# A change to a kernel

A Trainium2 kernel in raw Bass for eight cores. Each change is traced through the code before it is run; then its result is given, and at the end why.

## The inputs

From the reference program:

~~~python
D_MODEL = 1024
BATCH = 1
SEQ = 1024
DEPTH = 2
CHUNK = 64
N_EVEN = (DEPTH + 1) // 2
N_ODD = DEPTH // 2
D_FF = 4 * D_MODEL
RMS_EPS = 1e-6
RET_WIDTH = D_MODEL // 2
RET_HEADS = 4
RET_HEAD_DIM = RET_WIDTH // RET_HEADS
RET_ROPE_BASE = 10000.0
GN_EPS = 1e-5
POOL_WIDTH = D_MODEL - RET_WIDTH
POOL_WINDOWS = (2, 4, 8, 16)
POOL_GROUPS = len(POOL_WINDOWS)
POOL_GROUP_DIM = POOL_WIDTH // POOL_GROUPS
AB_IN_WIDTH = 4 * RET_WIDTH + POOL_WIDTH
AB_OUT_WIDTH = RET_WIDTH + POOL_WIDTH
ATT_HEADS = 16
ATT_HEAD_DIM = D_MODEL // ATT_HEADS
LEFT_CHUNKS = 8
BAND = (LEFT_CHUNKS + 1) * CHUNK
REL_CLIP = 128
N_REL = 2 * REL_CLIP + 1
NEG_INF = -1e30
kernel_name = "hybrid_retention_pool_chunkattn_trunk"
_drawn_inputs = setup_inputs
def setup_inputs(seed: int = 0) -> dict:
    key = jax.random.key(seed)
    ks = jax.random.split(key, 16)
    f32 = jnp.float32
    def nrm(k, shape, scale):
        return jax.random.normal(k, shape, f32) * scale
    return {
        "x": nrm(ks[0], (BATCH, SEQ, D_MODEL), 1.0),
        "mix_norm": 1.0 + nrm(ks[1], (DEPTH, D_MODEL), 0.05),
        "ffn_norm": 1.0 + nrm(ks[2], (DEPTH, D_MODEL), 0.05),
        "w_ffn_in": nrm(ks[3], (DEPTH, D_MODEL, D_FF), D_MODEL ** -0.5),
        "w_ffn_out": nrm(ks[4], (DEPTH, D_FF, D_MODEL), D_FF ** -0.5),
        "ab_w_in": nrm(ks[5], (N_EVEN, D_MODEL, AB_IN_WIDTH), D_MODEL ** -0.5),
        "ab_gn_gain": 1.0 + nrm(ks[6], (N_EVEN, RET_WIDTH), 0.05),
        "ab_w_pool": nrm(ks[7], (N_EVEN, POOL_GROUPS, POOL_GROUP_DIM, POOL_GROUP_DIM), POOL_GROUP_DIM ** -0.5),
        "ab_pool_scale": 1.0 + nrm(ks[8], (N_EVEN, POOL_WIDTH), 0.1),
        "ab_w_out": nrm(ks[9], (N_EVEN, AB_OUT_WIDTH, D_MODEL), AB_OUT_WIDTH ** -0.5),
        "c_w_qkv": nrm(ks[10], (N_ODD, D_MODEL, 3 * D_MODEL), D_MODEL ** -0.5),
        "c_rel_bias": nrm(ks[11], (N_ODD, ATT_HEADS, N_REL), 0.5),
        "c_w_out": nrm(ks[12], (N_ODD, D_MODEL, D_MODEL), D_MODEL ** -0.5),
        "final_norm": 1.0 + nrm(ks[13], (D_MODEL,), 0.05),
    }
def setup_inputs(seed=0):
    import zlib
    import numpy as np
    out = dict(_drawn_inputs(seed))
    spreads = {}
    factors = {'ab_gn_gain': 2.897, 'c_rel_bias': 2.669}
    for name, (base, spread) in spreads.items():
        noise = np.random.default_rng([zlib.crc32(name.encode()), seed]).standard_normal(out[name].shape)
        drawn = base * np.exp(spread * noise) if base else spread * noise
        out[name] = __import__('jax').numpy.asarray(drawn.astype(out[name].dtype))
    for name, factor in factors.items():
        out[name] = (out[name] * factor).astype(out[name].dtype)
    return out
~~~

## The kernel

This version passes the check below. Parts that the changes do not touch are left out, as marked.

~~~python
from contextlib import ExitStack
import concourse.bass as bass
from concourse import mybir
CORES = 8
P = 128
D = 1024
S = 1024
KT = D // P
OWN = S // CORES
CHUNK = 64
BACK = 8 * CHUNK
WIN = BACK + OWN
PRE = S - WIN
WB, PB = WIN // P, PRE // P
HW = WIN // 2
BANK = 512
RET_HEADS = 4
POOL_WINDOWS = (16, 8, 4, 2)
GROUPS = len(POOL_WINDOWS)
HALO = max(POOL_WINDOWS)
EDGE = max(POOL_WINDOWS)
FB = 4
PAIRS = 8
DH = 64
TURNED = ((3, (0, 1)), (5, (2, 3)), (6, (4, 5)), (7, (6,)), (None, (7,)))
TURNED_IN = {g: i for i, (g, _) in enumerate(TURNED)}
OUT1 = [(j, half) for j in range(KT // 2 - 2) for half in (0, 1)] + [
    (j, half) for half in (0, 1) for j in (KT // 2 - 2, KT // 2 - 1)]
RMS_EPS = 1e-6
GN_EPS = 1e-5
MASKED = -1e30
RET_TURN = 5
WARM_UP = 9
KB = PB + WB - 1
U_V0 = 0
U_K0 = U_V0 + KT // 2
U_HEAD = U_K0 + RET_HEADS
U_OUT0 = U_HEAD + 3 * RET_HEADS
U_MLP0 = U_OUT0 + KT
U_K1 = U_MLP0 + 2 * KT * FB
U_VQ = U_K1 + 1
U_K1B = U_VQ + 2 * KT
U_OUT1 = U_K1B + PAIRS - 1
# ... lines 44 to 51 stand in the diff
LAST_PARTS = ((0,), (1, 2))
Y_CUT = 384
AHEAD = 5
IN1 = [(j, p) for js in ((0, 1), *((j,) for j in range(2, 2 * FB))) for ps in ((0, 1), (2, 3)) for j in js for p in ps]
IN1_END = [max(n for n, (i, _) in enumerate(IN1) if i == j) for j in range(2 * FB)]
HIDDEN_TURN, HIDDEN_HI = 4, 5
C_K0 = 0
C_HEAD = C_K0 + RET_HEADS
C_OUT0 = C_HEAD + 3 * RET_HEADS
C_MLP0 = C_OUT0 + KT
C_K1 = C_MLP0 + KT * FB
PAIRS_FB = KT // 2
PRODUCTS = 7 * PAIRS_FB
SUMS = ("M5", "M7", "M6", "M3")
MINUS = ("M6", "M7", "M4")
HALF_SLOTS = 2 * SLOTS
EARLY = HALF_SLOTS - 1
def product_order():
    order = []
    for j in range(PAIRS_FB - 1):
        order += [(j, "M1"), (j, "M5"), (j, "M2")] + [(j - 1, "M4")] * (j > 0) + [(j, "M6"), (j, "M3"), (j, "M7")]
    j = PAIRS_FB - 1
    return order + [(j, "M1"), (j, "M5"), (j - 1, "M4"), (j, "M6"), (j, "M2"), (j, "M7"), (j, "M3"), (j, "M4")]
ORDER = product_order()
AT = {jm: x for x, jm in enumerate(ORDER)}
T_ID = 0
T_GN = T_ID + P
T_PS = T_GN + RET_HEADS
T_CNT = T_PS + GROUPS
T_KD = T_CNT + GROUPS * WB * EDGE
T_ALL = T_KD + RET_HEADS * KB
F32 = mybir.dt.float32
F32R = mybir.dt.float32r
ALU = mybir.AluOpType
ACT = mybir.ActivationFunctionType
AX = mybir.AxisListType
class Chain:
    def __init__(self, eng, sem):
        self.eng, self.sem, self.k = eng, sem, 0
    def link(self, ins):
        ins.then_inc(self.sem, 1)
        self.k += 1
        self.eng.wait_ge(self.sem, self.k)
def is_up(u):
    return U_MLP0 <= u < U_K1 and (u - U_MLP0) // KT % 2 == 0
def whole(n):
    return sum(not is_up(u) for u in range(n))
def places(first, more, skip_up=False):
    free, made, taken, products = [(i, None, N_UNITS) for i in range(first)], first, [], []
    for u in range(N_UNITS):
        if skip_up and is_up(u):
            if (u - U_MLP0) % KT == 0:
                for x in range(0, PRODUCTS, 2):
                    place, before, times = free.pop(0)
                    products += [(2 * place + half, before) for half in (0, 1)]
                    free.append((place, ("product", len(products) - 1), times - 1))
            taken.append((None, None))
            continue
        new = more.get(u, [])
        free = [(made + i, None, times) for i, times in enumerate(new)] + free
        made += len(new)
        place, before, times = free.pop(0)
        taken.append((place, before))
# ... lines 115 to 121 stand in the diff
    return 1 if LAND[u][1] is None else landing(LAND[u][1]) + 1
def halves(x):
    return x.rearrange("p (c n) -> p c n", c=2)
def trunk(nc, weights, x_in, gains_in, small, rot, decay, w_pool, bias_in, gain_in, out):
    with ExitStack() as ctx:
        def sb(name, shape, dt=F32):
            return ctx.enter_context(nc.sbuf_tensor(name, shape, dt))
        def sem(name):
            return ctx.enter_context(nc.semaphore(name))
        def place():
            return (nc.sbuf_base + 31) // 32 * 32
        def alias(name, shape, dt, offset):
            return nc.alloc_sbuf_tensor_at(name, shape, dt, offset=offset)
        x_at = place()
        X = sb("X", [P, KT, WIN])
        g_at = place()
        G_hi = sb("G_hi", [P, KT, HALO + WIN], F32R)
        G_lo = sb("G_lo", [P, KT, HALO + WIN], F32R)
        a_at = place()
        A_hi = sb("A_hi", [P, KT, WIN], F32R)
        A_lo = sb("A_lo", [P, KT, WIN], F32R)
        raw = sb("raw", [P, RAW, D])
        W_hi = sb("W_hi", [P, SLOTS, D], F32R)
        W_lo = sb("W_lo", [P, SLOTS, D], F32R)
        R = sb("R", [P, S])
        T = sb("T", [P, T_ALL])
# ... lines 148 to 154 stand in the diff
        KD = sb("KD", [P, RET_HEADS * KB])
        v_sum = sb("v_sum", [P, (PB + WB) * RET_HEADS])
        row = sb("row", [P, 4 * 2 * PAIRS])
# ... lines 158 to 166 stand in the diff
            return M[:, at:at + n]
        ident = T[:, T_ID:T_ID + P]
        Gp_hi = alias("Gp_hi", [P, KT, PRE], F32R, a_at)
        Gp_lo = alias("Gp_lo", [P, KT, PRE], F32R, a_at + 4 * KT * PRE)
        Xf = X[:, :, :].rearrange("p k n -> p (k n)")
        V0 = [Xf[:, BANK * b:BANK * (b + 1)] for b in range(PB + WB)]
        def a_lo(name, k, n):
            return alias(name, [P, n], F32, a_at + 4 * WIN * (KT + k))
        k_tok = a_lo("k_tok", 3, KB * P)
        kp = alias("kp", [P, PRE], F32, a_at + 4 * (WIN * (KT + 3) + KB * P))[:, :]
        state = [a_lo(f"state{h}", k, WB * P) for h, k in enumerate((5, 2, 6, 7))]
        cos, sin = m(0, S), m(1024, S)
        kT = [m(2048 + WIN * h, WIN) for h in range(RET_HEADS)]
        TR = m(4608, S)
        qT, q_dec, gate, sg, O, sq, probs = (m(5632 + WIN * i, WIN) for i in range(7))
        XP = m(5632, KT * PRE).rearrange("p (k n) -> p k n", k=KT)
        dec = m(10112, RET_HEADS * 2 * P)
        HWIN = HALO + WIN
        tok, summed = m(11136, HWIN), [m(11792, HWIN), TR[:, 0:HWIN]]
        pooled_y = m(12448, WIN)
        SQ = [TR, m(11136, S)]
        T_hi = alias("T_hi", [P, 3, PAIRS_FB, HW], F32R, m_at)
        T_lo = alias("T_lo", [P, 3, PAIRS_FB, HW], F32R, m_at + 4 * 3 * PAIRS_FB * HW)
        c_at = 6 * PAIRS_FB * HW
        c1 = [m(c_at + WIN * i, WIN) for i in (0, 1)]
        c2 = [m(c_at + WIN * (2 + i), WIN) for i in (0, 1)]
        SQ1, SS2 = [m(12160 + WIN * i, WIN) for i in (0, 1)], m(0, WIN)
        scaled = [m(c_at + WIN * (4 + i), WIN) for i in (0, 1)]
        diff, diff_g, b22_g, *t_sum = (m(c_at + WIN * 4 + HW * i, HW) for i in range(6))
        V1 = alias("V1", [P, WB, D], F32, a_at)
        ks_at = a_at + 4 * WB * D
        K_s = [[alias(f"K_s{i}{a}", [P, WIN], F32R, ks_at + 4 * WIN * (2 * i + a)) for a in (0, 1)] for i in (0, 1)]
        K_lo = [alias(f"K_lo{i}", [P, WIN], F32R, ks_at + 4 * WIN * (4 + i)) for i in (0, 1)]
        XT = m(0, D)
        Q_s = [alias(f"Q_s{a}", [P, PAIRS, P], F32R, m_at + 4 * (1024 + D * a)) for a in (0, 1)]
        Q_tok = O_tok = m(3072, D)
        AT_hi = alias("AT_hi", [P, KT, P], F32R, m_at + 4 * 4096)
        AT_lo = alias("AT_lo", [P, KT, P], F32R, m_at + 4 * 5120)
        prob = [m(6144 + WIN * i, WIN) for i in (0, 1)] + [
            alias(f"prob{i}", [P, WIN], F32, ks_at + 4 * WIN * (4 + i))[:, :] for i in (2, 3)]
        PT = [m(7424 + WIN * a, WIN) for a in (0, 1)]
        gain_row = m(8704, D)
        K_in = m(9728, WIN)
        bias = [m(10368 + WIN * i, WIN) for i in range(4)] + [Xf[:, D * IN_X:D * IN_X + WIN]]
        NBIAS = len(bias)
        N_hi = alias("N_hi", [P, KT, P], F32R, m_at + 4 * 1024)
        N_lo = alias("N_lo", [P, KT, P], F32R, m_at + 4 * 2048)
        h_relu = [m(6144 + BANK * i, BANK) for i in (0, 1)]
        h_sq = [m(7168 + BANK * i, BANK) for i in (0, 1)]
        Y = m(10752, D)
        XG = m(11776, D)
        XS = [m(9728 + BANK * i, BANK) for i in (0, 1)]
        H_hi = alias("H_hi", [P, KT * FB, P], F32R, g_at)
        H_lo = alias("H_lo", [P, KT * FB, P], F32R, g_at + 4 * KT * FB * P)
        more = [[alias(f"more{i}{lo}", [P, D], F32R, a_at + 4 * D * at) for lo, at in enumerate(pair)]
                for i, pair in enumerate(((WB, WB + 1), (0, 1), (2, 3), (WB + 2, WB + 3), (4, WB + 4)))]
        in_g_hi = alias("in_g_hi", [P, IN_G_SLOTS, D], F32R, g_at)
        in_g_lo = alias("in_g_lo", [P, IN_G_SLOTS, D], F32R, g_at + 4 * IN_G_SLOTS * D)
        in_g = alias("in_g", [P, ONCE + IN_G, D], F32, g_at + 8 * IN_G_SLOTS * D)
        def landed_at(u):
            n = LAND[u][0]
# ... lines 228 to 233 stand in the diff
        def raw_quarter(u, second):
            return landed_at(u).rearrange("p (m two c) -> p two m c", two=2, c=P)[:, second]
        def product_w(x, lo):
            at = BANK * (HALF_SPLIT[x][0] % 2)
            return (W_hi, W_lo)[lo][:, HALF_SPLIT[x][0] // 2, at:at + BANK]
        def blocks4(x):
            return x.rearrange("p (m c) -> p m c", c=P)
        def product_raw(fb, j, name):
            u1, u2 = up_units(fb, j)
            if name == "M5":
                return blocks4(sum5[:, :])
            return raw_quarter(u2 if name in ("M7", "M4") else u1, name in ("M2", "M3", "M4"))
        def up_units(fb, j):
            u = U_MLP0 + 2 * KT * fb + 2 * j
            return u, u + 1
        def up_bank(j, of):
            return ((4, 5, 6), (7, 2, 3))[j % 2][of]
        def up_ps(j, of):
            return PS[:, up_bank(j, of), 0:HW]
        def w_part(u, lo):
            n = SPLIT[u][0]
            if n < SLOTS:
                return (W_hi, W_lo)[lo][:, n, :]
            n -= SLOTS
# ... lines 258 to 264 stand in the diff
        x_again = [sem(f"x_again{i}") for i in (0, 1)]
        const_landed, const_set, rot_landed = sem("const_landed"), sem("const_set"), sem("rot_landed")
        gains_landed, first_landed, first_lo = sem("gains_landed"), sem("first_landed"), sem("first_lo")
        gp_hi, gp_ready = sem("gp_hi"), sem("gp_ready")
        dec_landed, wp_landed = sem("dec_landed"), sem("wp_landed")
        g_hi, g_ready, sq_ready, ss_added = sem("g_hi"), sem("g_ready"), sem("sq_ready"), sem("ss_added")
        stat_done, ss_ready, sd_ready, inv_ready = sem("stat_done"), sem("ss_ready"), sem("sd_ready"), sem("inv_ready")
        spread_done, r_ready = sem("spread_done"), sem("r_ready")
        v_done, v_read = sem("v_done"), sem("v_read")
        k_rot, k_turned, k_decayed = sem("k_rot"), sem("k_turned"), sem("k_decayed")
        state_done, state_ready = sem("state_done"), sem("state_ready")
        q_rot, q_decayed, gate_sg = sem("q_rot"), sem("q_decayed"), sem("gate_sg")
        score_done, p_ready, pv_done = sem("score_done"), sem("p_ready"), sem("pv_done")
        o_squared, gn_sd = sem("o_squared"), sem("gn_sd")
        gn_inv, o_scaled, ret_turned, gn_done = sem("gn_inv"), sem("o_scaled"), sem("ret_turned"), sem("gn_done")
        head_hi, head_ready = sem("head_hi"), sem("head_ready")
        pooled, mix_done, pool_hi, pool_ready = sem("pooled"), sem("mix_done"), sem("pool_hi"), sem("pool_ready")
        a_hi, a_ready = sem("a_hi"), sem("a_ready")
        v1_done, v1_read, q1_read = sem("v1_done"), sem("v1_read"), sem("q1_read")
        q1_turned, qs_hi, qs_ready = sem("q1_turned"), sem("qs_hi"), sem("qs_ready")
        x_turned, xt_copied = sem("x_turned"), sem("xt_copied")
        k1_hi, k1_ready = sem("k1_hi"), sem("k1_ready")
        bias_landed = [sem(f"bias_landed{i}") for i in range(NBIAS)]
        s_done, negm_ready, exp_done, share_ready = sem("s_done"), sem("negm_ready"), sem("exp_done"), sem("share_ready")
        pt_done, pt_ready, o_done, o_ready = sem("pt_done"), sem("pt_ready"), sem("o_done"), sem("o_ready")
        ot_done, at_hi, at_ready = sem("ot_done"), sem("at_hi"), sem("at_ready")
        xt_added, xt_sq, xt_sd, xt_inv, xg_ready = (
            sem("xt_added"), sem("xt_sq"), sem("xt_sd"), sem("xt_inv"), sem("xg_ready"))
        up_hi, up_ready, up_done, up_sum = sem("up_hi"), sem("up_ready"), sem("up_done"), sem("up_sum")
        q_kept, r_kept, u_kept, q_read = sem("q_kept"), sem("r_kept"), sem("u_kept"), sem("q_read")
        c12_made, c22_made, c21_made, x_made = sem("c12_made"), sem("c22_made"), sem("c21_made"), sem("x_made")
        diff_made, first_hi, first_ready = sem("diff_made"), sem("first_hi"), sem("first_ready")
        diff_scaled, b22_scaled, b2_hi, b2_ready = sem("diff_scaled"), sem("b22_scaled"), sem("b2_hi"), sem("b2_ready")
        t_made, t_hi, t2_ready, t3_ready, t4_ready = (
            sem("t_made"), sem("t_hi"), sem("t2_ready"), sem("t3_ready"), sem("t4_ready"))
        n_turned, n_hi, n_ready = sem("n_turned"), sem("n_hi"), sem("n_ready")
        h_relued, h_squared, h_turned = sem("h_relued"), sem("h_squared"), sem("h_turned")
        h_hi, h_ready = sem("h_hi"), sem("h_ready")
        gain_landed, out_landed = sem("gain_landed"), sem("out_landed")
        y_ready = [sem("y_ready0"), sem("y_ready1")]
        dve_step, act_step = sem("dve_step"), sem("act_step")
        block = ctx.enter_context(nc.Block())
        def pair_of(c):
            return 2 * (c % 2)
        def window_of(c):
            return PS[:, pair_of(c):pair_of(c) + 2, 0:HW]
        def value_bank(half, b):
            return ((2, 3, 4, 0, 1), (5, 2, 3, 4, 0))[half][b]
        V1_UNITS = [(U_VQ + KT * half + 2 * j, half, j) for half in (0, 1) for j in range(KT // 2)]
        def o_ps(n):
            return PS[:, 5, HW:HW + DH] if n % 2 == 0 else PS[:, 7, P:P + DH] if n < 2 * PAIRS - 3 else PS[:, 3, 0:DH]
        def ot_ps(i):
            pairs = TURNED[i][1]
            return PS[:, 4 if i == len(TURNED) - 1 else 2, 0:P * len(pairs)], slice(pairs[0], pairs[-1] + 1)
        def turned_at(k):
            return PS[:, (2, 3, 6, 7)[k % 4], P * (k // 4):P * (k // 4 + 1)]
        PT_PS = PSf[:, 6 * BANK:6 * BANK + WIN]
        @block.sync
        def _(sp):
            def unit(u):
                place, before = LAND[u]
                if before is not None and is_up(before):
                    fb, n = divmod(before - U_MLP0, 2 * KT)
                    sp.wait_ge(up_ready, PRODUCTS * fb + AT[n // 2, ("M3", "M4")[n % 2]] + 1)
                elif before is not None:
                    sp.wait_ge(w_lo, whole(before + 1))
                elif u >= U_IN_G:
# ... lines 332 to 337 stand in the diff
                    sp.dma_start(raw[:, 0, 0:BANK], weights[0, :, 0:BANK]).then_inc(first_landed, 16)
                sp.dma_start(XP[:, k, :], x_in[k, :, 0:PRE]).then_inc(xp_landed[k], 16)
                sp.dma_start(X[:, k, :], x_in[k, :, PRE:S]).then_inc(x_landed[k], 16)
                if k == 0:
                    sp.dma_start(raw[:, 0, BANK:D], weights[0, :, BANK:D]).then_inc(raw_landed[0], 16)
                elif k % 2 == 0:
                    unit(k // 2)
            for u in range(KT // 2, N_UNITS):
                unit(u)
            for half, cols in enumerate((slice(0, Y_CUT), slice(Y_CUT, D))):
                sp.wait_ge(y_ready[half], 1)
                sp.dma_start(out[:, cols], Y[:, cols]).then_inc(out_landed, 16)
            sp.wait_ge(out_landed, 32)
        @block.gpsimd
        def _(pool):
# ... lines 353 to 359 stand in the diff
                pool.dma_start(X[:, k, :], x_in[k, :, PRE:S]).then_inc(x_again[k // 4], 16)
            pool.wait_ge(r_ready, 3)
            for n in range(2 * PAIRS):
                if n >= NBIAS:
                    pool.wait_ge(negm_ready, n - NBIAS + 1)
                elif n == NBIAS - 1:
                    pool.wait_ge(xt_copied, 2)
                pool.dma_start(bias[n % NBIAS], bias_in[n]).then_inc(bias_landed[n % NBIAS], 16)
                if n == NBIAS - 1:
                    pool.dma_start(gain_row, gain_in).then_inc(gain_landed, 16)
        @block.tensor
        def _(pe):
            def passes(u, hi, lo):
                return (w_part(u, 0), hi), (w_part(u, 0), lo), (w_part(u, 1), hi)
            def col_unit(u, c, hi, lo, first=HALO, width=HW, order=range(KT), ready=None, before={}, prior=False):
                pe.wait_ge(w_lo, whole(u + 1))
                if c < 2:
                    pe.wait_ge(v_read, 5 + c)
                else:
                    pe.wait_ge(unit_read, c - 1)
                for n, k in enumerate(order):
                    if n in before:
                        before[n]()
                    if ready is not None:
                        pe.wait_ge(*ready(k))
                    for i, (w, x) in enumerate(passes(u, hi, lo)):
                        for half in (0, 1):
                            last = pe.matmul(PS[:, pair_of(c) + half, 0:width], w[:, P * k:P * (k + 1)],
                                             x[:, k, first + width * half:first + width * (half + 1)],
                                             start=(n == 0 and i == 0), stop=(n == KT - 1 and i == 2))
                        if prior:
                            x = Gp_hi if x is hi else Gp_lo
                            last = pe.matmul(PS[:, 4 + c % 2, 0:PRE], w[:, P * k:P * (k + 1)], x[:, k, :],
                                             start=(n == 0 and i == 0), stop=(n == KT - 1 and i == 2))
                last.then_inc(unit_done, 1)
            def row_tile(to, u, kk, hi, lo, start, stop):
                cols = slice(BANK * kk, BANK * (kk + 1))
                for i, (x, w) in enumerate(((hi, 0), (lo, 0), (hi, 1))):
                    last = pe.matmul(to, x, w_part(u, w)[:, cols], start=start and i == 0, stop=stop and i == 2)
                return last
            def spread(at, cols):
                for b in range(cols.shape[1]):
                    last = pe.transpose(PSf[:, at + P * b:at + P * (b + 1)], cols[:, b:b + 1].to_broadcast([P, P]), ident)
                return last
            def norm_sums(v, blocks, bank=6):
                pe.wait_ge(ss_added, KT * (v + 1))
                for b in range(blocks):
                    at = bank * BANK + P * b
                    last = pe.transpose(PSf[:, at:at + P], (SS2 if v == 2 else R)[:, P * b:P * (b + 1)], ident)
                last.then_inc(stat_done, 1)
            def norm_spread(v, blocks, bank=6):
                pe.wait_ge(inv_ready, v + 1)
                spread(bank * BANK, R_tok[:, 0:blocks]).then_inc(spread_done, 1)
            def wide(to, w, x):
                for c in range(0, WIN, BANK):
                    n = min(BANK, WIN - c)
                    last = pe.matmul(PSf[:, to * BANK + c:to * BANK + c + n], w, x[:, c:c + n], start=True, stop=True)
                return last
            def turn_keys(h):
                pe.wait_ge(k_rot, h + 1)
                if h:
                    pe.wait_ge(state_ready, h)
                for b in range(KB):
                    of = kp[:, P * b:P * (b + 1)] if b < PB else kT[h][:, P * (b - PB):P * (b - PB + 1)]
                    last = pe.transpose(PSf[:, 6 * BANK + P * b:6 * BANK + P * (b + 1)], of, ident)
                last.then_inc(k_turned, 1)
            def states(h):
                pe.wait_ge(k_decayed, h + 1)
                for b in range(KB):
                    at = 6 * BANK + P * max(0, b - PB + 1)
                    last = pe.matmul(PSf[:, at:at + P], k_tok[:, P * b:P * (b + 1)], V0[b][:, P * h:P * (h + 1)],
                                     start=(b == 0 or b >= PB), stop=(b >= PB - 1))
                last.then_inc(state_done, 1)
            def retention(h):
                def block(x, b):
                    return x[:, P * b:P * (b + 1)]
                pe.wait_ge(q_rot, h + 1)
                if h:
                    pe.wait_ge(gn_done, h)
                for b in range(WB):
# ... lines 440 to 458 left out
            def pool_product(i):
                if i == 0:
                    pe.wait_ge(wp_landed, 16)
                pe.wait_ge(pooled, i + 1)
                wide(6, WP[:, P * i:P * (i + 1)], pooled_y).then_inc(mix_done, 1)
# ... lines 464 to 511 left out
            for n in range(KT):
                col_unit(U_OUT0 + n, C_OUT0 + n, A_hi, A_lo, first=0, order=(0, 1, 2, 4, 5, 6, 3, 7),
                         ready=mixed if n == 0 else None, before={4: lambda: pool_product(GROUPS - 1)} if n == 0 else {})
# ... lines 515 to 533 left out
            for fb in range(FB):
# ... lines 535 to 567 left out
                if fb == 0:
                    pe.wait_ge(r_ready, 2)
# ... lines 570 to 590 left out
            for u, half, j in V1_UNITS:
# ... lines 592 to 608 left out
                if j == 0 and half == 0:
                    pe.wait_ge(r_ready, 3)
# ... lines 611 to 619 left out
            def key_tiles(g, ks):
                u = U_K1B + g - 1
# ... lines 622 to 635 left out
            def out_tile(j, half, kk):
                u, k = U_OUT1 + OUT1.index((j, half)), 2 * j + kk
# ... lines 638 to 656 left out
            def scores1(g, a):
# ... lines 658 to 663 left out
                if g:
# ... lines 665 to 667 left out
                    elif g - 2 in TURNED_IN:
# ... lines 669 to 705 left out
            for g in range(PAIRS):
# ... lines 707 to 723 left out
                elif g < PAIRS - 1:
# ... lines 725 to 776 left out
        def _(act):
# ... lines 778 to 783 left out
            def split_product(x):
# ... lines 785 to 788 left out
                if name == "M1":
                    act.wait_ge(raw_landed[LAND[u1][0]], 16 * landing(u1))
                elif name == "M4":
                    act.wait_ge(raw_landed[LAND[u2][0]], 16 * landing(u2))
                elif name in SUMS:
# ... lines 794 to 796 left out
            def split(u):
                if u >= N_UNITS:
                    return
                act.wait_ge(raw_landed[LAND[u][0]], 16 * landing(u))
# ... lines 801 to 803 left out
                elif u >= U_MORE_SLOTS:
                    act.wait_ge(o_done, 2 * PAIRS)
                elif u >= U_KEYS_SLOT:
                    act.wait_ge(s_done, 2 * PAIRS)
                elif u >= U_IN_G_SLOTS:
                    act.wait_ge(unit_done, whole(U_OUT1))
# ... lines 810 to 814 left out
            def norm_root(v, blocks):
                act.wait_ge(ss_ready, v + 1)
                act.activation(sd_tok[:, 0:blocks], ss_tok[:, 0:blocks], ACT.Sqrt, bias=eps[:, 0:1],
                               scale=1.0 / D).then_inc(sd_ready, 1)
            def norm_factor(v, width, bank=6, func=ACT.Copy):
                act.wait_ge(spread_done, v + 1)
                act.activation(R[:, 0:width], PSf[:, bank * BANK:bank * BANK + width], func).then_inc(r_ready, 1)
# ... lines 822 to 841 left out
            def decay_keys(h):
                act.wait_ge(k_turned, h + 1)
                if h == 0:
                    act.wait_ge(r_ready, 1)
# ... lines 846 to 898 left out
            for k in range(KT):
                ahead(U_OUT0, k)
                if k == 0:
                    pool_split(GROUPS - 1)
# ... lines 903 to 931 left out
            for fb in range(FB):
                for i, (j, name) in enumerate(ORDER):
# ... lines 934 to 953 left out
                    elif i in (PRODUCTS - 4, PRODUCTS - 2):
# ... lines 955 to 994 left out
            act.wait_ge(r_ready, 3)
# ... lines 996 to 1023 left out
            split(U_K1B + 2)
# ... lines 1025 to 1027 left out
            split(U_K1B + 3)
            exp(0)
            exp(1)
            for g in range(PAIRS):
                if g + 2 < PAIRS:
                    keys_hi(g + 2)
                if g + 3 < PAIRS:
# ... lines 1035 to 1037 left out
                    split(U_K1B + g + 4)
# ... lines 1039 to 1041 left out
                else:
                    i = U_OUT1 + 2 + 3 * (g + 3 - PAIRS)
# ... lines 1044 to 1076 left out
            def hidden_hi(j):
                act.wait_ge(h_turned, j + 1)
                act.wait_ge(w_lo, whole(U_IN_G + IN_G + ONCE))
# ... lines 1080 to 1103 left out
            act.activation(fin[:, 4:5], fin[:, 3:4], ACT.Sqrt, bias=eps[:, 0:1], scale=1.0 / D).then_inc(xt_sd, 1)
# ... lines 1105 to 1108 left out
        def _(dve):
            link = Chain(dve, dve_step).link
            def split(u):
                if u >= N_UNITS:
# ... lines 1113 to 1132 left out
            def inverse_root(v, blocks):
# ... lines 1134 to 1136 left out
                dve.wait_ge(r_ready, v + 1)
# ... lines 1138 to 1148 left out
            for k in range(KT):
# ... lines 1150 to 1154 left out
                if k == 0:
                    split_first(1, raw_landed[0], w_lo)
# ... lines 1157 to 1308 left out
            def split_product(x):
# ... lines 1310 to 1316 left out
                if name == "M1":
                    for u in up_units(fb, j):
                        dve.wait_ge(raw_landed[LAND[u][0]], 16 * landing(u))
# ... lines 1320 to 1331 left out
                elif name == "M2":
# ... lines 1333 to 1370 left out
            for k in range(KT):
                ahead(U_OUT0, k)
                if k == 0:
                    pool_low(GROUPS - 1)
# ... lines 1375 to 1387 left out
            for fb in range(FB):
                for i, (j, name) in enumerate(ORDER):
# ... lines 1390 to 1411 left out
                    elif i in (PRODUCTS - 4, PRODUCTS - 2):
# ... lines 1413 to 1421 left out
                for k in range(KT):
                    ahead(u, k)
                    if fb == 0 and k == 0:
                        dve.wait_ge(r_ready, 2)
# ... lines 1426 to 1436 left out
            def keys_in(g):
                dve.wait_ge(unit_done, whole((U_K1 if g == 0 else U_K1B + g - 1) + 1))
# ... lines 1439 to 1494 left out
            split(U_K1B + 2)
# ... lines 1496 to 1498 left out
            split(U_K1B + 3)
# ... lines 1500 to 1502 left out
            for g in range(PAIRS):
# ... lines 1504 to 1511 left out
                if g + 3 < PAIRS:
                    split(U_K1B + g + 4)
# ... lines 1514 to 1517 left out
                if g + 2 == PAIRS:
                    split(U_OUT1 + 4)
# ... lines 1520 to 1522 left out
                else:
                    split(U_OUT1 + {5: 2, 6: 5, 7: 8}[g])
                output(2 * g + 1)
                if PAIRS - 3 <= g < PAIRS - 1:
                    split(U_OUT1 + {5: 3, 6: 6}[g])
            outputs_lo(len(TURNED) - 1)
            def residual(half):
                cols = slice(BANK * half, BANK * (half + 1))
                dve.wait_ge(unit_done, whole(U_OUT1 + OUT1.index((KT // 2 - 1, half)) + 1))
# ... lines 1532 to 1562 left out
            for n in range(2 * KT * FB):
# ... lines 1564 to 1566 left out
                if n == KT * FB + 8:
                    dve.wait_ge(xt_sq, 2)
                    link(dve.tensor_tensor(stat[:, 2:3], stat[:, 0:1], stat[:, 1:2], ALU.add))
                    link(dve.tensor_scalar(stat[:, 2:3], stat[:, 2:3], 1.0 / D, RMS_EPS, ALU.mult, ALU.add))
# ... lines 1571 to 1581 left out
            dve.tensor_scalar(Y[:, Y_CUT:D], XG[:, Y_CUT:D], fin[:, 5:6], None, ALU.mult).then_inc(y_ready[1], 1)
def _col(w):
    return list(w.reshape(KT, P, -1, P).transpose(2, 1, 0, 3).reshape(-1, P, D))
def _rows(w, half):
    return list(w[:, BANK * half:BANK * (half + 1)].reshape(-1, 2, P, BANK).transpose(0, 2, 1, 3).reshape(-1, P, D))
# ... lines 1587 to 1611 left out
def kernel(x, mix_norm, ffn_norm, w_ffn_in, w_ffn_out, ab_w_in, ab_gn_gain, ab_w_pool, ab_pool_scale, ab_w_out,
# ... lines 1613 to 1623 left out
    groups = np.arange(GROUPS)[::-1]
# ... lines 1625 to 1632 left out
    units += _col(ab_w_out[0].reshape(KT, P, D)[made].reshape(D, D))
    for fb in range(FB):
        cols = slice(fb * D, (fb + 1) * D)
        units += _col(w_ffn_in[0][:, cols]) + _col(w_ffn_out[0][cols])
    keys = _col(w_qkv[:, D:2 * D])
    units += keys[:1]
    for half in (0, 1):
        for v, q in zip(_rows(w_qkv[:, 2 * D:], half), _rows(w_qkv[:, :D], half)):
# ... lines 1641 to 1649 left out
    assert len(weights) == N_UNITS
# ... lines 1651 to 1656 left out
    padded = np.concatenate([np.zeros((S - OWN, D), np.float32), x[0]])
    shared = {
# ... lines 1659 to 1661 left out
        "w_pool": ab_w_pool[0][groups].transpose(1, 0, 2).reshape(P, GROUPS * P),
        "gain_in": np.broadcast_to(final_norm, (P, D)),
# ... lines 1664 to 1666 left out
    for core in range(CORES):
        rot, cnt, seen = _core_tables(core)
        small = np.concatenate(
            [np.eye(P, dtype=np.float32)]
            + [ab_gn_gain[0].reshape(RET_HEADS, P).T, ab_pool_scale[0].reshape(GROUPS, P)[groups].T, cnt, key_decay],
# ... lines 1672 to 1680 left out
    names = ("weights", "x_in", "gains_in", "small", "rot", "decay", "w_pool", "bias_in", "gain_in")
    args = [nc.dram_tensor(name, maps[0][name].shape, F32, kind="ExternalInput").ap() for name in names]
    out = nc.dram_tensor("out", (OWN, D), F32, kind="ExternalOutput").ap()
# ... lines 1684 to 1686 left out
~~~

## The check

Each version is built for the chip and then run in the instruction-level simulator with its race detector on. The run must end, and the outputs must be finite and agree with the reference within bounds. A version can fail by a data race, a semaphore race, a deadlock, NaN or inf, wrong values, a read of memory that it has not written, or a refusal by the build. The simulator fills memory that was never written with NaN and refuses most reads of bytes that still belong to an earlier tile.

## Change 1, to the kernel above

~~~diff
--- before.py
+++ after.py
@@ -44,8 +44,8 @@
 U_IN1 = U_OUT1 + KT
 U_BACK1 = U_IN1 + KT * FB
 N_UNITS = U_BACK1 + KT * FB
-RAW, IN_X, IN_G, ONCE = 4, 4, 2, 4
-U_IN_X, U_IN_G = U_K1B + 4, U_OUT1 + 6
+RAW, SPARE, IN_X, IN_G, ONCE = 4, 2, 4, 2, 4
+U_SPARE, U_IN_X, U_IN_G = U_VQ + 4, U_K1B + 4, U_OUT1 + 6
 SLOTS, IN_G_SLOTS, MORE_SLOTS = 3, 2, 4
 U_IN_G_SLOTS, U_KEYS_SLOT, U_MORE_SLOTS = U_OUT1 + 2, U_IN1 + 2, U_IN1 + 3
 PARTS = ((0, BANK), (BANK, BANK // 2), (BANK + BANK // 2, BANK // 2))
@@ -115,7 +115,7 @@
         if times > 1:
             free.append((place, u, times - 1))
     return (taken, products) if skip_up else taken
-LAND = places(RAW, {U_IN_X: IN_X * [N_UNITS], U_IN_G: IN_G * [N_UNITS] + ONCE * [1]})
+LAND = places(RAW, {U_SPARE: SPARE * [N_UNITS], U_IN_X: IN_X * [N_UNITS], U_IN_G: IN_G * [N_UNITS] + ONCE * [1]})
 SPLIT, HALF_SPLIT = places(SLOTS, {U_IN_G_SLOTS: IN_G_SLOTS * [2], U_KEYS_SLOT: [N_UNITS],
                                    U_MORE_SLOTS: MORE_SLOTS * [N_UNITS]}, skip_up=True)
 def landing(u):
@@ -148,7 +148,8 @@
         gains = sb("gains", [P, 4 * KT])
         warm = sb("warm", [P, P])
         eps = sb("eps", [P, 2])
-        WP = sb("WP", [P, GROUPS * P])
+        spare = sb("spare", [P, D])
+        WP, sum5 = spare[:, 0:GROUPS * P], spare[:, D - BANK:D]
         R_tok = sb("R_tok", [P, PB + WB])
         ss_tok = sb("ss_tok", [P, PB + WB])
         sd_tok = sb("sd_tok", [P, PB + WB])
@@ -158,9 +159,8 @@
         stat = sb("stat", [P, 8])
         gn_stat = sb("gn_stat", [P, 3 * WB + 1])
         fin = sb("fin", [P, 8])
-        sum5 = sb("sum5", [P, BANK])
         m_at = place()
-        M = sb("M", [P, 13440])
+        M = sb("M", [P, 13952])
         PS = ctx.enter_context(nc.psum_tensor("PS", [P, 8, BANK], F32))
         PSf = PS[:, :, :].rearrange("p b n -> p (b n)")
         def m(at, n):
@@ -228,6 +228,9 @@
             if n < RAW:
                 return raw[:, n, :]
             n -= RAW
+            if n < SPARE:
+                return (spare[:, :], m(12928, D))[n]
+            n -= SPARE
             if n < IN_X:
                 return Xf[:, D * n:D * (n + 1)]
             return in_g[:, (n - IN_X - IN_G) % (IN_G + ONCE), :]
@@ -258,7 +261,7 @@
             if n < IN_G_SLOTS:
                 return (in_g_hi, in_g_lo)[lo][:, n, :]
             return more[n - IN_G_SLOTS][lo][:, :]
-        raw_landed = [sem(f"raw_landed{i}") for i in range(RAW + IN_X + IN_G + ONCE)]
+        raw_landed = [sem(f"raw_landed{i}") for i in range(RAW + SPARE + IN_X + IN_G + ONCE)]
         w_hi, w_lo, unit_done, unit_read = sem("w_hi"), sem("w_lo"), sem("unit_done"), sem("unit_read")
         x_landed = [sem(f"x_landed{i}") for i in range(KT)]
         xp_landed = [sem(f"xp_landed{i}") for i in range(KT)]
@@ -332,6 +335,8 @@
                     sp.wait_ge(unit_done, whole(U_OUT1))
                 elif u >= U_IN_X:
                     sp.wait_ge(xt_copied, 2)
+                elif u >= U_SPARE:
+                    sp.wait_ge(r_ready, 3)
                 sp.dma_start(landed_at(u), weights[u]).then_inc(raw_landed[place], 16)
             for k in range(KT):
                 if k == 0:
@@ -353,7 +358,7 @@
             pool.wait_ge(x_landed[KT - 1], 16)
             pool.dma_start(T[:, :], small).then_inc(const_landed, 16)
             pool.dma_start(M[:, 0:2 * S], rot).then_inc(rot_landed, 16)
-            pool.dma_start(WP[:, :], w_pool).then_inc(wp_landed, 16)
+            pool.dma_start(WP, w_pool).then_inc(wp_landed, 16)
             pool.dma_start(dec, decay).then_inc(dec_landed, 16)
             pool.wait_ge(pv_done, WB * RET_HEADS)
             for k in range(KT):
~~~

### Trace

1. The diff, hunk by hunk.
 - Constants: `SPARE = 2` and `U_SPARE = U_VQ + 4` are new.
 - `LAND`: two extra landing places open at `U_SPARE`.
 - SBUF: `WP` and `sum5` become columns 0:512 and 512:1024 of a new `spare` [P, 1024]. The old `WP` and `sum5` tensors go. `M` grows from 13440 to 13952 columns.
 - `landed_at`: place 4 is `spare`, place 5 is `m(12928, D)`, and later places shift by two.
 - `raw_landed`: 14 semaphores become 16.
 - Sync queue: a fresh place at `u >= U_SPARE` waits on `r_ready` 3.
 - Gpsimd: `dma_start(WP, w_pool)`.

2. Place numbering. `places` starts with `made = 4`. At `U_SPARE` it puts places 4 and 5 at the front of `free`, and `made` becomes 6. At `U_IN_X` it makes 6 to 9, and at `U_IN_G` 10 to 15.
 - In `landed_at`, n = 4 gives index 0 (`spare`) and n = 5 gives 1 (`M`).
 - n = 6 falls through both subtractions to 0, which is `Xf[:, 0:1024]`; n = 9 gives `Xf[:, 3072:4096]`.
 - n = 10 gives n = 4 after the subtractions, and (4 - 6) % 6 = 4; n = 11 gives 5; n = 12 to 15 give 0 to 3. This is the mapping before the change.
 - The highest semaphore index is 15, and the list has 4+2+4+2+4 = 16. The declared semaphores come to about 154 with the new two, below the 256 on the core, of which some are reserved.

3. Rotation. Unit `U_VQ + 3` takes the raw place that `U_K1` used. Unit `U_VQ + 4` takes place 4 and `U_VQ + 5` takes place 5, both with `before` None. Unit `U_VQ + 6` takes the raw place of `U_VQ` and waits on `w_lo` at `whole(U_VQ + 1)`. Later units have earlier predecessors than before, so their `w_lo` waits only get looser. `landing(u)` counts along the same chain: 1 for a fresh place, then one more per reuse, so the 16-multiples match each place's semaphore. All up units lie below `U_K1`, so `raw_quarter` never meets a spare place.

4. Which branch do fresh units take? The chain is `before` first, then `U_IN_G`, `U_IN_X`, `U_SPARE`. Units `U_VQ + 4` and `U_VQ + 5` are below `U_IN_X = U_K1B + 4`, so they meet `sp.wait_ge(r_ready, 3)`. Units 0 to 3 are below `U_SPARE` and take no new wait. The fresh places at `U_IN_X` and `U_IN_G` keep their old waits.

5. Does the wait stop the load queue for ever? The queue blocks every unit from `U_VQ + 4` until the third norm factor is written by `norm_factor(2)`. A cycle needs ACT, DVE or PE to want `U_VQ + 4` before that.
 - PE waits in the first of `V1_UNITS` on `r_ready` 3, behind unit `U_VQ`, so by then it has completed at most `U_VQ`.
 - Whole units in this stretch rotate over `SLOTS = 3` split slots. With `U_VQ` finished, the slots hold at most `U_VQ + 1`, `U_VQ + 2` and `U_VQ + 3`.
 - A split of `U_VQ + 3` overwrites the slot of `U_VQ`, which PE reads before that wait. A split of `U_VQ + 4` overwrites that of `U_VQ + 1`, which PE reads only after `r_ready` 3.
 The body of `ahead` is left out, but splitting `U_VQ + 4` ahead of the norm would need a slot whose reader waits for that norm. Units up to `U_VQ + 3` are issued without the new wait. No cycle follows.

6. Place 4 and its old owners. `WP` is loaded early by gpsimd and awaited by PE through `wp_landed` 16. Its last read is `pool_product(GROUPS - 1)`, inside the first `U_OUT0` unit. `r_ready` 3 passes through PE's `spread_done` 3, which is later in PE order; the Trainium skill's TensorE page says matmuls complete in program order. `sum5` is used by the M5 products, whose last is in fb = 3. PE consumes each product only after both halves are ready, and the third norm comes after the block's outputs are added. So the DMA into columns 0:1024 is behind both. Neither name appears in the printed layer 1 code.

7. Are the two halves of `spare` disjoint? `WP` is 0:512 and `sum5` is 512:1024. An early `sum5` write cannot touch `WP`. `WP[:, P*i:P*(i+1)]` with i = 3 ends at 512. `blocks4(sum5[:, :])` splits 512 into 4 by 128. Both are contiguous float32 SBUF views, as the old tensors were. The DMA destination `WP` is [128, 512] against `w_pool` [128, 512].

8. Place 5 is M columns 12928 to 13951, ending exactly at the new size. Which names reach past 12928?
 - `pooled_y` covers 12448 to 13087 and is read in layer 0 only.
 - `SQ1[1]` covers 12800 to 13439, with the squares of norm 2.
 - Layer 1: `bias[3]` ends at 12928, `XG` at 12800, `Y` at 11776. The early `SQ[1]`, at 11136, ends at 12160, and `t_sum` at 12160.
 `SQ1[1]` is the risky one. `norm_sums` waits `ss_added` 24 for v = 2, so the adds that read the squares are done before `stat_done`, root, inverse, spread and `r_ready` 3. The pool queue's load into `bias[3]`, 12288 to 12927, depends on the same chain for the same squares. The new DMA has that chain in front of it. After that nothing printed shares those columns.

9. Reuse of places 4 and 5 within layer 1. The next landing waits on `w_lo` past the previous occupant. DVE's low part follows ACT's high part, so both readers of the raw bytes are finished, as for the raw places.

10. SBUF in bytes per partition. X 20480, G 41984, A 40960, raw 16384, W 24576, R 4096 give 148480. T is 484 columns: 1936, rounded to 1952. Then gains 128, warm 512, eps 32 give 151104. `spare` 4096, three token tiles 96, KD 128, v_sum 128, row 256, stat 32, gn_stat 64, fin 32 give 155936. M is 55808, so the total is 211744. The limit is about 208 KiB, 212992, leaving 1248 bytes for whatever the builder puts first. The sum fits, with a thin margin. The growth is only M's 2048 bytes, since `spare` equals the two tensors it replaces.

11. Weighing. The numbering, waits and ownership hold. The riskiest new access is the DMA into `m(12928, D)` over the norm squares in `SQ1[1]`, closed by `sp.wait_ge(r_ready, 3)` behind `pe.wait_ge(ss_added, KT * (v + 1))`. What is left is the 1248-byte margin and the unprinted `ahead`. The forecast is that the version passes.

Verdict before the run: it passes the check (chance of passing: 88 in 100).

### Result

The version passed the check. It also gave the right result on a Trainium2 chip.

## Why change 1 passed

A near version failed with a data race:

~~~text
RaceCondition: Single-core race (core 0)
WRITE(M) without proper synchronization with prior op WRITE(M) that updates raw_landed5 to 16, but this WRITE only waited on raw_landed5 >= 0. Both are SDMA packets (numbered per (queue, engine) ring, over the whole run, in the order their producers registered them): prior is packets on HWDGE queue of SP (qSPDynamicHW) engines 0,1,2,3,4,5,6,7,8,9,10,11,12,13,14,15 (#115 on engine 0); current is packets on SWDGE queue 0 (qPoolDynamic) engines 0,1,2,3,4,5,6,7,8,9,10,11,12,13,14,15 (#15 on engine 0): different DMA queues, and nothing but a waited semaphore orders packets across queues. Remedy: wa [cut]
[cut]
~~~

From that version to this one:

~~~diff
--- before.py
+++ after.py
@@ -161,5 +161,5 @@
         fin = sb("fin", [P, 8])
         m_at = place()
-        M = sb("M", [P, 13824])
+        M = sb("M", [P, 13952])
         PS = ctx.enter_context(nc.psum_tensor("PS", [P, 8, BANK], F32))
         PSf = PS[:, :, :].rearrange("p b n -> p (b n)")
@@ -230,5 +230,5 @@
             n -= RAW
             if n < SPARE:
-                return (spare[:, :], m(12800, D))[n]
+                return (spare[:, :], m(12928, D))[n]
             n -= SPARE
             if n < IN_X:
~~~

The easiest place to break is the lower edge of place 5 in `M`. `bias = [m(10368 + WIN * i, WIN) for i in range(4)]` puts `bias[3]` at columns 12288 to 12927, since `WIN` is 640. The line `return (spare[:, :], m(12928, D))[n]` starts at the next column, and `M` of 13952 ends where place 5 ends.

The near version had `m(12800, D)`, columns 12800 to 13823, so 128 columns lay in both. Its message names an SP packet that writes `M` and takes `raw_landed5` to 16, then a Pool-queue write that waited only on `raw_landed5 >= 0`. `raw_landed5` belongs to place 5. The second write is a load of `bias[3]` by `pool.dma_start(bias[n % NBIAS], bias_in[n])`, the only Pool-queue load into `M` that reaches column 12800. Both queues wait for `r_ready` 3, which puts them behind the norm but not behind each other.

The deciding rule is in the message, and the Trainium skill's DMA page agrees: only a waited semaphore orders DMAs on different queues. Here the columns are disjoint, so no order between them is needed.

The older bytes of place 5, `SQ1[1]` up to column 13439, are protected by `sp.wait_ge(r_ready, 3)`.

The trace in hindsight. The forecast was right. Step 8 decided it: it lists `bias[3]` as ending at 12928, the start of place 5, which is the edge the near version crossed. Step 11 ranks `SQ1[1]` as the riskiest overlap instead; its closing wait is real, but the near run shows the concurrent Pool load as the tight neighbour.

Recounted: 154 semaphores, 211744 bytes, about 1,100 bytes to spare.

Step 5 rested on the left-out body of `ahead`, and step 6 partly on left-out `sum5` and fb-loop lines. The pass settles the possible deadlock, the ownership of `spare` and the space margin for this build; the chip run also gave the right result.

To carry over. When a DMA landing place is carved from a shared buffer, compute both end columns against every region that another DMA queue fills in the same phase. A wait common to both queues orders neither against the other, so unless one queue also waits for the other's DMA to land, their columns must be disjoint.
